# A change to a kernel

A Trainium2 kernel in raw Bass. Each change is traced through the code before it is run; then its result is given, and at the end why.

## The inputs

From the reference program:

~~~python
D_MODEL = 1024
BATCH = 1
SEQ = 256
DEPTH = 1
ATTN_HEAD_DIM = 64
ATTN_HEADS = D_MODEL // ATTN_HEAD_DIM
ATTN_KV_HEADS = ATTN_HEADS // 4
ATTN_GROUP = ATTN_HEADS // ATTN_KV_HEADS
WINDOW = 128
MLSTM_HEADS = 8
MLSTM_V_DIM = D_MODEL // MLSTM_HEADS
MLSTM_QK_DIM = MLSTM_V_DIM // 2
MLSTM_CHUNK = 64
CONV_WIDTH = 4
GATE_SOFTCAP = 15.0
D_FF = ((8 * D_MODEL // 3 + 127) // 128) * 128
FFN_RESIDUAL_WEIGHT = 0.5
NORM_EPS = 1e-6
SZ_AQ = ATTN_HEADS * ATTN_HEAD_DIM
SZ_AK = ATTN_KV_HEADS * ATTN_HEAD_DIM
SZ_AV = ATTN_KV_HEADS * ATTN_HEAD_DIM
SZ_MQ = MLSTM_HEADS * MLSTM_QK_DIM
SZ_MK = MLSTM_HEADS * MLSTM_QK_DIM
SZ_MV = MLSTM_HEADS * MLSTM_V_DIM
SZ_MO = MLSTM_HEADS * MLSTM_V_DIM
SZ_MI = MLSTM_HEADS
SZ_MF = MLSTM_HEADS
SZ_GATES = 2 * D_MODEL
F_OFFSET = SPLIT_POINTS[7]
IN_WIDTH = SPLIT_POINTS[8] + SZ_GATES
MEM_TOKENS = 256
EPS = 1e-6
GLA_HEADS = 4
GLA_DK = 64
GLA_DV = 128
GLA_GATE_RANK = 16
GLA_GATE_NORM = 16.0
GLA_CHUNK = 64
MLA_HEADS = 8
MLA_V = 64
def setup_inputs(seed=0):
    out = dict(first_inputs(seed))
    for name, value in second_inputs(seed + 1).items():
        if name != "x":
            out[name + "_2"] = value
    return out
def setup_inputs(seed=0):
    import zlib
    import numpy as np
    out = dict(_drawn_inputs(seed))
    spreads = {}
    factors = {'attn_sinks': 7.427,
     'mlstm_head_norm': 2.941,
     'norm_mix_2': 3.087,
     'gla_gate_b_2': 2.87,
     'gla_out_norm_2': 7.546,
     'mla_q_a_norm_2': 8.0,
     'mla_kv_a_norm_2': 8.0,
     'mla_q_norm_2': 8.0,
     'mla_k_norm_2': 8.0,
     'norm_xa_2': 8.0,
     'norm_mem_2': 8.0,
     'xa_q_norm_2': 8.0,
     'xa_k_norm_2': 8.0,
     'norm_ffn_2': 13.47,
     'ffn_conv_b_2': 18.749}
    for name, (base, spread) in spreads.items():
        noise = np.random.default_rng([zlib.crc32(name.encode()), seed]).standard_normal(out[name].shape)
        drawn = base * np.exp(spread * noise) if base else spread * noise
        out[name] = __import__('jax').numpy.asarray(drawn.astype(out[name].dtype))
    for name, factor in factors.items():
        out[name] = (out[name] * factor).astype(out[name].dtype)
    return out
~~~

## The kernel

This version passes the check below. Parts that the changes do not touch are left out, as marked.

~~~python
import numpy as np
import concourse.bass as bass
from concourse import mybir
from contextlib import ExitStack
P = 128
T = 256
TB = T // P
D = 1024
DC = D // P
FF = 2816
FC = FF // P
FP = FC // 2
SLAB = 11 * 256
# ... lines 14 to 21 left out
V_FFN1, V_MIX, V_FFN2, V_FINAL, V_MIX2, V_XA, V_MEM, V_FFN3 = 0, 8, 16, 24, 32, 40, 48, 56
# ... lines 23 to 40 left out
def shared_signals():
    kinds = [
        ("norm", ("hi", "lo", "sq", "ps", "ss", "sd", "rc", "sp", "rs"), (4, 4, 4, 3, 1, 1, 1, 1, 1),
# ... lines 44 to 48 left out
    for kind, signals, each, stages in kinds:
        for sig, n in zip(signals, each):
            base = 0
            for st, units in stages:
                found[f"{st}_{sig}"] = (f"{kind}_{sig}", base)
# ... lines 54 to 60 left out
    for sem, order in chains.items():
        base = 0
        for sig, n in order:
            found[sig] = (sem, base)
# ... lines 65 to 85 left out
def build(nc, A, consts, out):
    f32, f32r, i32 = mybir.dt.float32, mybir.dt.float32r, mybir.dt.int32
    ALU, ACT = mybir.AluOpType, mybir.ActivationFunctionType
    MUL, ADD, SUB, MAX, MIN = ALU.mult, ALU.add, ALU.subtract, ALU.max, ALU.min
    SLAB0, ACC0, SLABS = first_numbers()
    ctx = ExitStack()
    with ctx:
        def sb(name, shape, dt=f32, scope=ctx):
            return scope.enter_context(nc.sbuf_tensor(name, shape, dt))
        sems = {}
        def S(name):
            name = SHARED.get(name, (name, 0))[0]
            if name not in sems:
                sems[name] = ctx.enter_context(nc.semaphore("s_" + name))
            return sems[name]
        def signal(name, count):
            return S(name), SHARED.get(name, (name, 0))[1] + count
        raw = sb("raw", [P, 2, SLAB])
# ... lines 104 to 109 stand in the diff
        vec = sb("vec", [P, 256])
        std = sb("std", [P, 512])
        rstd = sb("rstd", [P, 512])
        bav = sb("bav", [P, 256])
        with ExitStack() as sc:
            bmv = sb("bmv", [P, 1024], scope=sc)
# ... lines 116 to 120 left out
        wif = sb("wif", [P, DC, 16])
        walr = sb("walr", [P, DC, 16])
# ... lines 123 to 126 left out
        root = sb("root", [P, 4])
        rcol = sb("rcol", [P, 4])
        g1raw = sb("g1raw", [8, P])
        rope_c = sb("rope_c", [P, T])
        rope_s = sb("rope_s", [P, T])
        rmx = sb("rmx", [P, 2, 4])
# ... lines 133 to 140 stand in the diff
            hh = sb("hh", [P, FC, T], f32r, scope=sc)
            hl = sb("hl", [P, FC, T], f32r, scope=sc)
            sil = sb("sil", [P, 512], scope=sc)
            hid = sb("hid", [P, 512], scope=sc)
            gpad = sb("gpad", [P, 2, T + 2], scope=sc)
            gcv = sb("gcv", [P, 512], scope=sc)
# ... lines 147 to 152 left out
        with ExitStack() as sc:
# ... lines 154 to 176 left out
            with ExitStack() as s2:
                bh = sb("bh", [P, DC, T], f32r, scope=s2)
                bl = sb("bl", [P, DC, T], f32r, scope=s2)
                ch = sb("ch", [P, DC, T], f32r, scope=s2)
                cl = sb("cl", [P, DC, T], f32r, scope=s2)
                mgb = sb("mgb", [P, 512], scope=s2)
                mgs = sb("mgs", [P, 512], scope=s2)
        with ExitStack() as sc:
# ... lines 185 to 218 left out
            with ExitStack() as s1:
                mh = sb("mh", [P, DC, T], f32r, scope=s1)
                ml = sb("ml", [P, DC, T], f32r, scope=s1)
# ... lines 222 to 228 left out
        Q = [ctx.enter_context(nc.psum_tensor(f"part{i}", [P, 512], f32)) for i in range(6)]
# ... lines 230 to 236 left out
        def col(n, lo=0, hi=P):
            return vec[lo:hi, n:n + 1]
        def pairs(t, j):
            return t[:, 2 * j:2 * j + 2, :].rearrange("p c t -> p (c t)")
        def rpair(t, j):
            return t[:, :, :].rearrange("p c t -> p (c t)")[:, bass.ds(j * 512, 512)]
        def f(ap):
            return ap.bitcast(f32)
# ... lines 245 to 250 left out
        def loaded(eng, s, i=0):
            eng.wait_ge(*signal(f"raw{s % 2}", 16 * (s // 2 + 1) + 16 * i))
        def lo_ready(eng, s, i, half):
            eng.wait_ge(*signal("w_lo", 2 * s + half + 1 + 4 * i))
        def slab_used(eng, s, i=0, half=1):
            eng.wait_ge(*signal("w_used", 2 * s + half + 1 + 4 * i))
# ... lines 257 to 278 left out
        def parts(kind, t, slot):
            r = raw[:, slot, :]
# ... lines 281 to 292 left out
        def split_hi(act, s, i=0):
            if s >= SLABS:
                return
            loaded(act, s, i)
            slot = s % 2
            if s in EXTRA:
                slab_used(act, s - 2)
                todo = parts(EXTRA[s], wh, slot)
                for n, (d, r) in enumerate(todo):
                    ins = nc.scalar.activation(d, r, ACT.Copy)
                ins.then_inc(S("w_hi"), 2)
                return
            nk, nw = shape_of(s)
            for half, (a, b) in enumerate(halves(nk)):
                if s >= 2:
                    slab_used(act, s - 2, i, half if shape_of(s - 2) == (nk, nw) and s - 2 not in EXTRA else 1)
                nc.scalar.activation(wh[:, slot, a * nw:b * nw], raw[:, slot, a * nw:b * nw],
                                     ACT.Copy).then_inc(S("w_hi"), 1)
        def split_lo(dve, s, i=0):
            if s >= SLABS:
                return
            slot = s % 2
            if s in EXTRA:
                dve.wait_ge(*signal("w_hi", 2 * s + 2))
                for (d, r), (h, _) in zip(parts(EXTRA[s], wl, slot), parts(EXTRA[s], wh, slot)):
                    ins = nc.vector.tensor_tensor(d, r, f(h), SUB)
                ins.then_inc(S("w_lo"), 2)
                return
            nk, nw = shape_of(s)
            for half, (a, b) in enumerate(halves(nk)):
                dve.wait_ge(*signal("w_hi", 2 * s + half + 1 + 4 * i))
                nc.vector.tensor_tensor(wl[:, slot, a * nw:b * nw], raw[:, slot, a * nw:b * nw],
                                        f(wh[:, slot, a * nw:b * nw]), SUB).then_inc(S("w_lo"), 1)
        block = ctx.enter_context(nc.Block())
# ... lines 327 to 333 stand in the diff
                if s >= 2:
                    sp.wait_ge(*signal("w_lo", 2 * s - 2 + 4 * i))
                nk, nw = shape_of(s)
                if kind == "pe":
                    d = raw[:, s % 2, 0:8 * 160].rearrange("p (k c) -> p k c", k=8)
                elif kind == "uq":
                    d = raw[:, s % 2, 0:1536].rearrange("p (k c) -> p k c", k=2)
                elif kind == "ukv":
                    d = raw[:, s % 2, 0:1024]
                else:
                    d = raw[:, s % 2, 0:nk * nw].rearrange("p (k c) -> p k c", k=nk)
                sp.dma_start(d, src).then_inc(S(f"raw{s % 2}"), 16)
            def many(name, w, first):
                s0, count = SLAB0[name], dict((n, c) for n, c, _ in STAGES)[name]
                def body(i):
                    for r in range(2):
                        load(s0 + r, i, w[:, :, bass.ds(first + i * 512 + r * 256, 256)])
                if count > 2:
                    with sp.Fori(0, count // 2) as i:
# ... lines 353 to 355 left out
            def gains_and_biases():
# ... lines 357 to 361 left out
                for v, name in rows:
                    n = A[name].shape[1] // P
                    todo.append((vraw[v:v + n, 0, :], A[name][0].rearrange("(c p) -> c p", p=P)))
                todo.append((vraw[V_FINAL:V_FINAL + 8, 0, :], A["final_norm"].rearrange("(c p) -> c p", p=P)))
                todo.append((vraw[V_HEAD:V_HEAD + 8, 0, :], A["mlstm_head_norm"][0]))
                b = A["b_in"][0]
                for v, lo, n in ((V_BQ, I_AQ, 10), (V_BMQK, I_MQK, 8), (V_BMO, I_MO, 8), (V_BG, I_G, 16)):
                    todo.append((vraw[v:v + n, 0, :], b[lo:lo + n * P].rearrange("(c p) -> c p", p=P)))
                for v, name in ((V_MLAQ, "mla_q_norm_2"), (V_MLAK, "mla_k_norm_2")):
                    g = A[name]
                    todo += [(vraw[v:v + 1, 0, 0:96], g), (vraw[v:v + 1, 0, 96:112], g[:, 80:96]),
                             (vraw[v:v + 1, 0, 112:128], g[:, 64:80])]
                todo.append((vraw[0:3 * FC, 1, :], A["ffn_conv_w_2"][0].rearrange("j (c p) -> (j c) p", p=P)))
                todo.append((vraw[3 * FC:4 * FC, 1, :], A["ffn_conv_b_2"][0].rearrange("(c p) -> c p", p=P)))
                todo.append((vraw[4 * FC:4 * FC + 32, 1, :], A["mlstm_conv"][0].rearrange("j (c p) -> (j c) p", p=P)))
                for d, s in todo:
                    sp.dma_start(d, s).then_inc(S("vec_in"), 16)
                assert len(todo) == VEC_LOADS
            def feed_forward(up, down, gate_w, up_w, down_w):
                g = gate_w.rearrange("(k p) c -> p k c", p=P)
# ... lines 382 to 388 stand in the diff
                with sp.Fori(1 if s0 == 0 else 0, FP) as i:
                    for r, w in ((0, g), (1, u)):
                        sp.wait_ge(*signal("w_lo", 2 * (s0 + r) - 2 + 4 * i))
                        d = raw[:, (s0 + r) % 2, 0:2048].rearrange("p (k c) -> p k c", k=8)
                        sp.dma_start(d, w[:, :, bass.ds(i * 256, 256)]).then_inc(S(f"raw{(s0 + r) % 2}"), 16)
                d = down_w.rearrange("(k p) c -> p k c", p=P)
                s0 = SLAB0[down]
                with sp.Fori(0, 4) as i:
                    for r in range(2):
                        load(s0 + r, i, d[:, 11 * r:11 * r + 11, bass.ds(i * 256, 256)])
            feed_forward("f1u", "f1d", A["ffn1_w_gate"][0], A["ffn1_w_up"][0], A["ffn1_w_down"][0])
# ... lines 400 to 405 left out
            many("pa", A["w_proj_attn"][0].rearrange("(k p) c -> p k c", p=P), 0)
            many("pm", A["w_proj_mlstm"][0].rearrange("(k p) c -> p k c", p=P), 0)
            many("wo", A["w_out"][0].rearrange("(k p) c -> p k c", p=P), 0)
            feed_forward("f2u", "f2d", A["ffn2_w_gate"][0], A["ffn2_w_up"][0], A["ffn2_w_down"][0])
            s0 = SLAB0["w2"]
            for k, c in enumerate((J_CQ, None, J_Q, J_K, J_V, J_V + 256, J_OG, J_OG + 256)):
                if k == 1:
                    load(s0 + k, 0, win2[:, :, J_CKV:J_CKV + 160], "pe")
                else:
                    load(s0 + k, 0, win2[:, :, c:c + 256])
                if k == 3:
                    sp.wait_ge(*signal("n5_ss", 1))
                    sp.dma_start(memraw[:, :, :], A["mem_2"][0].rearrange("(b p) c -> p b c", p=P)).then_inc(S("mem_in"), 16)
            kv = A["xa_w_kv_2"][0].rearrange("(k p) c -> p k c", p=P)
            load(SLAB0["uq"], 0, A["mla_w_uq_2"][0].rearrange("(k p) c -> p k c", p=P), "uq")
            load(SLAB0["xk0"], 0, kv[:, :, 0:256])
            load(SLAB0["ukv"], 0, A["mla_w_ukv_2"][0], "ukv")
            load(SLAB0["xk1"], 0, kv[:, :, 256:512])
            many("xv", kv, 512)
            many("wo2", A["w_out_2"][0].rearrange("(k p) c -> p k c", p=P), 0)
            many("xq", A["xa_w_q_2"][0].rearrange("(k p) c -> p k c", p=P), 0)
            many("xo", A["xa_w_o_2"][0].rearrange("(k p) c -> p k c", p=P), 0)
            feed_forward("f3u", "f3d", A["ffn_w_gate_2"][0], A["ffn_w_up_2"][0], A["ffn_w_down_2"][0])
            for tb in range(TB):
                sp.wait_ge(*signal("resa", tb + 1))
                sp.wait_ge(*signal("resd", tb + 1))
                sp.dma_start(out[0, tb * P:(tb + 1) * P, :], res[:, tb, :]).then_inc(S("stored"), 16)
            sp.wait_ge(*signal("stored", 16 * TB))
        @block.tensor
        def _(pe):
            mm = nc.tensor.matmul
            def normed_input(st):
                return lambda k: k % 2 == 0 and pe.wait_ge(*signal(st + "_lo", k // 2 + 1))
            def norm_sums(st):
                pe.wait_ge(*signal(st + "_ps", 3))
                if st == "n5":
                    pe.wait_ge(*signal("n5_ps2", 3))
                for c in range(2):
                    for b in range(TB):
                        t = slice(c * T + b * P, c * T + (b + 1) * P)
                        ins = mm(Q[0][:, T + b:T + b + 1], sq[:, 0, t], ones[:, 0:1],
                                 start=c + b == 0, stop=c == 1, skip_group_check=True)
                        if st == "n5":
                            ins = mm(Q[0][:, T + 2 + b:T + 3 + b], xn[:, c, b * P:(b + 1) * P], ones[:, 0:1],
                                     start=False, stop=c == 1, skip_group_check=True)
                ins.then_inc(S(st + "_ss"), 1)
# ... lines 452 to 463 left out
            def product(s, i, nk, n, xh, xl, k0=0, first=True, last=True, tokens=False,
                        before=None):
                o, slot = L[n % 2], s % 2
                for half, (ka, kb) in enumerate(halves(nk)):
                    lo_ready(pe, s, i, half)
                    for k in range(ka, kb):
                        if before is not None:
                            before(k)
                        for m in range(2):
                            dst = o[:, m * T:(m + 1) * T]
                            st = first and k == 0 and m == 0
                            en_ = last and k == nk - 1 and m == 1
                            if tokens:
                                c = slice(k * 256, (k + 1) * 256)
                                t = slice(m * P, (m + 1) * P)
                                xa, xb = xh[:, k0 + k, t], xl[:, k0 + k, t]
                                three = ((xa, wh[:, slot, c]), (xb, wh[:, slot, c]), (xa, wl[:, slot, c]))
                            else:
                                c = slice(k * 256 + m * P, k * 256 + (m + 1) * P)
                                xa, xb = xh[:, k0 + k, :], xl[:, k0 + k, :]
                                three = ((wh[:, slot, c], xa), (wh[:, slot, c], xb), (wl[:, slot, c], xa))
# ... lines 485 to 487 left out
            def opening(name, st, xh, xl, extra=None):
# ... lines 489 to 493 left out
                if extra is not None:
# ... lines 495 to 509 left out
            def feed_forward(up, down, st, then=None):
                s, n = SLAB0[up], ACC0[up]
                opening(up, st, ah, al)
                if then is not None:
                    then()
                with pe.Fori(1, FP) as i:
                    for r in range(2):
                        pe.wait_ge(free_sem(n + r), (n + r - 2) // 2 + 1 + i)
                        product(s + r, i, 8, n + r, ah, al)
                s, n = SLAB0[down], ACC0[down]
                for q in range(4):
                    open_acc(n + q)
                    for r in range(2):
                        if q == 0:
                            pe.wait_ge(*signal(up + "_hl", FP if r else 6))
                        product(s + 2 * q + r, 0, 11, n + q, hh, hl, k0=11 * r, first=r == 0, last=r == 1)
# ... lines 526 to 565 left out
            def head_sums(st, x, heads, bank, o0, first, rows=P):
                for j in range(heads // 2):
                    pe.wait_ge(*signal(st + "_hs", j + 1))
                    for c in range(2):
                        h = 2 * j + c
                        ins = mm(bank[0:8, o0:o0 + T], hot(h, rows), x[0:rows, j, c * T:(c + 1) * T],
                                 start=first and h == 0, stop=h == heads - 1, skip_group_check=True)
                ins.then_inc(S(st + "_ss"), 1)
            def spread(st, o0, heads, banks, wait):
                for j in range(heads // 2):
                    wait(j)
                    for c in range(2):
                        h = 2 * j + c
                        for x in (rh, rl):
                            ins = mm(banks[j % len(banks)][:, c * T:(c + 1) * T], sel(h), x[0:8, o0:o0 + T],
                                     start=c == 0 and x is rh, stop=c == 1 and x is rl, skip_group_check=True)
                    ins.then_inc(S(st + "_sp"), 1)
# ... lines 583 to 598 stand in the diff
                pe.wait_ge(*signal("g1_ok", 1))
                nc.tensor.transpose(Q[4][:, 0:VEC0], vraw[0:VEC0, 0, :], cst[0:VEC0, C_ID:C_ID + VEC0])
                nc.tensor.transpose(Q[4][:, P:P + VEC1], vraw[0:VEC1, 1, :], cst[0:VEC1, C_ID:C_ID + VEC1])\
                    .then_inc(S("vec_ps"), 1)
            feed_forward("f1u", "f1d", "n1", then=gains_in)
            opening("wq", "n2", ah, al)
            s, n = SLAB0["wq"], ACC0["wq"]
            for k in (2, 3):
                open_acc(n + k)
                product(s + k, 0, 8, n + k, ah, al)
            s, n = SLAB0["wkv"], ACC0["wkv"]
            open_acc(n)
            product(s, 0, 8, n, ah, al)
            open_acc(n + 1)
            product(s + 1, 0, 8, n + 1, ah, al, tokens=True)
            def if_products():
                pe.wait_ge(*signal("narrow", 2))
                for b in range(TB):
                    for k in range(DC):
                        ins = mm(Q[5][:, b * 16:(b + 1) * 16], xT[:, k, b * P:(b + 1) * P], wif[:, k, :],
                                 start=k == 0 and b == 0, stop=k == DC - 1, skip_group_check=True)
# ... lines 620 to 648 left out
            for m in range(MIX):
# ... lines 650 to 659 left out
                product(s + m, 0, 8, n + m, ah, al, tokens=4 <= m < 8,
# ... lines 661 to 663 left out
                elif m == 17:
# ... lines 665 to 718 left out
            for k in range(2, 8):
                open_acc(n + k)
                product(s + k, 0, 8, n + k, ah, al, tokens=k in (4, 5), before=mem_rows if k == 6 else None)
                if k == 2:
# ... lines 723 to 725 left out
                    mm(Q[3][:, T:512], ones, sq[:, 3, 0:T], start=False, stop=True, skip_group_check=True).then_inc(S("la_sum"), 1)
# ... lines 727 to 874 left out
            for b in range(TB):
                for g in range(2):
# ... lines 877 to 879 left out
                    for c in range(4):
                        ins = nc.tensor.transpose(Q[2 * b + g][:, c * P:(c + 1) * P],
                                                  xT[:, 4 * g + c, b * P:(b + 1) * P], ident)
                    ins.then_inc(S("res_ps"), 1)
        @block.scalar
        def _(act):
            A_ = nc.scalar.activation
            def norm_parts(st, g, ready, src=xT, xh=ah):
                for j in range(4):
                    ready(act, j)
                    for c in (2 * j, 2 * j + 1):
                        ins = A_(xh[:, c, :], src[:, c, :], ACT.Copy, scale=col(g + c))
                    ins.then_inc(S(st + "_hi"), 1)
                    ins = A_(sq[:, j, :], pairs(src, j), ACT.Square, scale=1.0 / 32)
                    if st == "n5":
                        for c in (2 * j, 2 * j + 1):
                            ins = A_(xn[:, c, :], src[:, c, :], ACT.Square, scale=col(V_FIN32 + c))
                    ins.then_inc(S(st + "_sq"), 1)
# ... lines 898 to 907 left out
            def stage_loop(name, nslabs, evac, st=None):
                s, n = SLAB0[name], ACC0[name]
                def body(i, last):
                    for r in range(2):
                        if last and r == 1:
                            split_hi(act, s + 2 * i + 2)
                        else:
                            split_hi(act, s + r + 1, i)
                        if st is not None and isinstance(i, int) and i + r == 0:
                            norm_root(st)
                        if evac is not None:
                            slab_used(act, s + r, i)
                            evac(i, r)
                looped(act, nslabs // 2, body, peel=st is not None and nslabs > 2)
            def feed_forward(up, down, st, conv=False, then=None):
                s, n = SLAB0[up], ACC0[up]
                def body(i, last):
                    if last:
                        split_hi(act, s + 2 * i + 2)
                    else:
                        split_hi(act, s + 2, i)
# ... lines 929 to 934 left out
                    if last:
                        split_hi(act, s + 2 * i + 3)
                    else:
                        split_hi(act, s + 3, i)
                    acc_freed(act, n + 1, i)
                    A_(rpair(hh, i), hid[:, :], ACT.Copy).then_inc(S(up + "_hh"), 1)
                    if then is not None and isinstance(i, int) and i == 0:
                        then()
                split_hi(act, s + 1)
                norm_root(st)
                looped(act, FP, body, peel=then is not None)
                s = SLAB0[down]
                for q in range(4):
                    if q > 0:
                        split_hi(act, s + 2 * q + 1)
                    split_hi(act, s + 2 * q + 2)
            def attention(st, units, prob, probT, sinks=False):
                def exps(u):
                    for h in range(4):
                        act.wait_ge(*signal(st + "_mx", 4 * u + h + 1))
                        w = units[u] * P
                        A_(prob[:, u % 2, h, 0:w], prob[:, u % 2, h, 0:w], ACT.Exp, bias=rmx[:, u % 2, h:h + 1],
                           scale=-1.0, accum_out=rsm[:, u % 2, h:h + 1]).then_inc(S(st + "_ex"), 1)
# ... lines 958 to 960 left out
                def transposed(u):
# ... lines 962 to 964 left out
                    for b in range(units[u]):
                        ins = A_(probT[:, b, :], Q[2 + b][:, :], ACT.Copy)
                    ins.then_inc(S(st + "_pt"), 1)
                return exps, transposed
            def in_turn(units, exps, transposed):
                exps(0)
                for u in range(units):
# ... lines 972 to 983 stand in the diff
                act.dma_start(dst, src).then_inc(S("small_in"), 16)
            small(bav[:, :], A["b_in"][:, I_AV:I_AV + 256].broadcast_to([P, 256]))
            small(bmv[:, :], A["b_in"][:, I_MV:I_MV + 1024].broadcast_to([P, 1024]))
            small(nsink[:, 0:16], A["attn_sinks"].broadcast_to([P, 16]))
            small(posi[:, :], A["positions_2"].broadcast_to([P, T]))
            small(wif[:, :, :], win[:, :, I_MI:I_MI + 16])
            small(walr[:, :, :], win2[:, :, J_ALR:J_ALR + 16])
            small(w2g[:, :], A["gla_gate_w2_2"][0])
            small(bif[:, 0:1], A["b_in"][0, I_MI:I_MI + 8].rearrange("(p a) -> p a", a=1))
            small(bif[:, 1:2], A["b_in"][0, I_MI + 8:I_MI + 16].rearrange("(p a) -> p a", a=1))
            act.wait_ge(*signal("consts", 16))
            def sines():
                act.wait_ge(*signal("angles", 1))
                A_(rope_c[64:P, :], rope_c[64:P, :], ACT.Sin)
                A_(rope_s[64:P, :], rope_s[64:P, :], ACT.Sin).then_inc(S("sines"), 1)
            feed_forward("f1u", "f1d", "n1", then=sines)
            norm_parts("n2", V_MIX, from_accs("f1d"))
            stage_loop("wq", 4, None, st="n2")
            stage_loop("wkv", 2, None)
            def sigmoid(m):
                name, v, dst, k = ("wmo", V_BMO, sigo, m - 8) if m < 12 else ("wg", V_BG, gate, m - 12)
                acc_freed(act, ACC0[name] + k)
                for half in range(2):
                    c = 2 * k + half
                    ins = A_(dst[:, c, :], stmp[:, k % 2, half * T:(half + 1) * T], ACT.Sigmoid, bias=col(v + c))
                ins.then_inc(S("sig"), 1)
            exps, transposed = attention("at", [1, 2] * 4, prob1, probT1, sinks=True)
            s_mix = SLAB0["wmqk"]
            for m in range(MIX):
                u, odd = divmod(m, 2)
                split_hi(act, s_mix + m + 1)
# ... lines 1015 to 1020 left out
                if m == 1:
                    act.wait_ge(*signal("if_T", 1))
                    act.wait_ge(*signal("if_b", 1))
                    A_(ti[:, 0:T], Q[4][0:8, 0:T], ACT.Tanh, bias=bif[:, 2:3], scale=1.0 / 15)
                    A_(ti[:, T:512], Q[4][0:8, T:512], ACT.Tanh, bias=bif[:, 3:4], scale=1.0 / 15).then_inc(S("if_use"), 1)
                    act.wait_ge(*signal("if_use", 1))
                    A_(lse[:, :], ti[:, T:512], ACT.Exp, scale=-15.0).then_inc(S("m_e"), 1)
                    act.wait_ge(*signal("m_e", 1))
                    A_(lse[:, :], lse[:, :], ACT.Ln, bias=1.0).then_inc(S("m_e"), 1)
                elif m == 17:
# ... lines 1031 to 1034 left out
                elif m == 18:
                    act.wait_ge(*signal("m_gm", 1))
                    A_(en[:, :], gm[:, :], ACT.Exp).then_inc(S("m_en"), 1)
            def m_weights(j):
                act.wait_ge(*signal("m_D", 4 * j + 4))
                v = wm[:, 2 * j:2 * j + 2, :]
                A_(v, v, ACT.Exp, scale=-1.0).then_inc(S("m_w"), 1)
# ... lines 1042 to 1044 left out
            for j in range(4):
                act.wait_ge(*signal("at_yo", 2 * j + 2))
                A_(pairs(ah, j), pairs(aq, j), ACT.Copy).then_inc(S("at_hi"), 1)
# ... lines 1048 to 1051 left out
            split_hi(act, s + 1)
            split_hi(act, s + 2)
            for j in range(4):
                act.wait_ge(*signal("m_nu", j + 1))
                A_(sq[:, j, :], pairs(xn, j), ACT.Square).then_inc(S("m_hs"), 1)
            split_hi(act, s + 3)
            act.wait_ge(*signal("m_v", 1))
            A_(gm[:, :], gm[:, :], ACT.Sqrt, bias=eps[0:8, :]).then_inc(S("m_sd"), 1)
            split_hi(act, s + 4)
            for j in range(4):
                act.wait_ge(*signal("mo_y", j + 1))
                A_(pairs(bh, j), pairs(xn, j), ACT.Copy).then_inc(S("mo_hi"), 1)
            s = SLAB0["pm"]
            for k in range(4):
                split_hi(act, s + k + 1)
                act.wait_ge(*signal("mg", k + 1))
                A_(pairs(ch, k), mgs[:, :], ACT.Copy).then_inc(S("mg_hi"), 1)
            stage_loop("wo", 4, None)
            norm_parts("n3", V_FFN2, from_accs("wo"))
            feed_forward("f2u", "f2d", "n3")
            norm_parts("n5", V_MIX2, from_accs("f2d"))
            s, n = SLAB0["w2"], ACC0["w2"]
            for k in range(8):
                split_hi(act, s + k + 1)
                if k == 0:
                    norm_root("n5")
                elif k == 2:
                    acc_freed(act, n)
                    A_(sq[:, 2, :], pairs(cq, 0), ACT.Square).then_inc(S("la_sq"), 1)
                    acc_freed(act, n + 1)
                    A_(sq[:, 3, 0:T], ckv[:, :], ACT.Square).then_inc(S("la_sq"), 1)
                    A_(kr[64:96, 1, :], kpe[64:96, :], ACT.Square).then_inc(S("kpe_sq"), 1)
                elif k == 3:
                    act.wait_ge(*signal("la_sum", 1))
                    A_(sq[:, 0, 0:T], Q[3][:, 0:T], ACT.Sqrt, bias=eps, scale=1.0 / 256)
                    A_(sq[:, 0, T:512], Q[3][:, T:512], ACT.Sqrt, bias=eps, scale=1.0 / P).then_inc(S("la_sd"), 1)
                elif k == 4:
                    act.wait_ge(*signal("la_n", 3))
                    A_(cqh[:, 0:2, :], cq[:, :, :], ACT.Copy).then_inc(S("la_hi"), 1)
                    A_(cqh[:, 2, :], ckv[:, :], ACT.Copy).then_inc(S("la_hi"), 1)
                elif k == 5:
# ... lines 1093 to 1095 left out
                    A_(lg[:, :], lg[:, :], ACT.Exp, scale=-1.0).then_inc(S("gl_l"), 1)
                    act.wait_ge(*signal("gl_l", 2))
                    A_(lg[:, :], lg[:, :], ACT.Ln, bias=1.0).then_inc(S("gl_l"), 1)
                elif k == 6:
# ... lines 1100 to 1102 left out
                    A_(lg[:, :], cum[:, :], ACT.Exp, scale=1.0 / 16).then_inc(S("gl_e"), 1)
                    act.wait_ge(*signal("gl_e", 1))
                    act.wait_ge(*signal("gl_d", 1))
                    A_(cum[:, :], cum[:, :], ACT.Exp, scale=-1.0 / 16).then_inc(S("gl_e"), 1)
                    A_(zg[:, :], zg[:, :], ACT.Exp, scale=-1.0 / 16).then_inc(S("gl_e"), 1)
                elif k == 7:
                    acc_freed(act, n + 6)
                    A_(pairs(sog, 0), stmp[:, 0, :], ACT.Silu).then_inc(S("sog"), 1)
            slab_used(act, s + 7)
            split_hi(act, SLAB0["xk0"])
            for j in range(4):
# ... lines 1114 to 1117 left out
                A_(sq[:, j, :], Q[2 + j][:, :], ACT.Square, scale=1.0 / 32).then_inc(S("n7_sq"), 1)
            acc_freed(act, n + 7)
            A_(pairs(sog, 1), stmp[:, 1, :], ACT.Silu).then_inc(S("sog"), 1)
# ... lines 1121 to 1128 left out
            A_(ketok[:, :, :].rearrange("p b c -> p (b c)"), Q[1][:, :], ACT.Copy).then_inc(S("gl_ketok"), 1)
            for j in range(4):
                acc_freed(act, ACC0["ukv"] + j)
                A_(xn[0:64, 2 * j:2 * j + 2, :], kh[0:64, 2 * j:2 * j + 2, :], ACT.Square).then_inc(S("mk_hs"), 1)
            norm_root("n7")
            act.wait_ge(*signal("mk_ss", 1))
            A_(r8[:, :], Q[4][0:8, :], ACT.Sqrt, bias=eps[0:8, :], scale=1.0 / 96).then_inc(S("ml_sd"), 1)
            split_hi(act, SLAB0["xv"])
            split_hi(act, SLAB0["xv"] + 1)
            for j in range(2):
                act.wait_ge(*signal("gl_or", 1))
                A_(sq[:, j, :], pairs(xn, j), ACT.Square).then_inc(S("gl_hs"), 1)
            act.wait_ge(*signal("gl_ss", 1))
            A_(gs8[:, 0:T], Q[3][0:8, 0:T], ACT.Sqrt, bias=eps[0:8, :], scale=1.0 / P).then_inc(S("gl_sd"), 1)
# ... lines 1143 to 1151 left out
            for j in range(2):
                act.wait_ge(*signal("go_y", j + 1))
                A_(pairs(ah, j), pairs(xn, j), ACT.Copy).then_inc(S("go_hi"), 1)
# ... lines 1155 to 1157 left out
            for j in range(2):
                act.wait_ge(*signal("ml_yo", 2 * j + 2))
                A_(pairs(ah, 2 + j), pairs(xn, 2 + j), ACT.Copy).then_inc(S("lo_hi"), 1)
# ... lines 1161 to 1166 left out
            for j in range(4):
                if j < 2:
                    acc_freed(act, ACC0["xq"] + j)
                A_(sq[:, j, :], pairs(xq, j), ACT.Square).then_inc(S("xx_hs"), 1)
            act.wait_ge(*signal("xx_ss", 1))
            A_(sx8[:, 0:T], Q[1][0:8, 0:T], ACT.Sqrt, bias=eps[0:8, :], scale=1.0 / P).then_inc(S("xx_sd"), 1)
            in_turn(2, *attention("xa", [2, 2], prob3, probT3))
            for j in range(2):
                act.wait_ge(*signal("xa_yo", 2))
                A_(pairs(mh, j), pairs(xn, j), ACT.Copy).then_inc(S("xo_hi"), 1)
# ... lines 1177 to 1179 left out
            for k in range(2):
                act.wait_ge(*signal("res_ps", 2 * k + 1))
                A_(res[:, k, 0:512], Q[2 * k][:, :], ACT.Copy).then_inc(S("resa"), 1)
        @block.vector
        def _(dve):
# ... lines 1185 to 1190 left out
            def row_parts(r, sig, o0=0):
                n = r.shape[1]
                link(V.tensor_copy(rh[:, o0:o0 + n], r))
                V.tensor_tensor(rl[:, o0:o0 + n], r, f(rh[:, o0:o0 + n]), SUB).then_inc(S(sig), 1)
            def norm_lows(st, g, src=xT, xh=ah, xl=al):
                for j in range(4):
                    dve.wait_ge(*signal(st + "_hi", j + 1))
                    for c in (2 * j, 2 * j + 1):
                        ins = V.scalar_tensor_tensor(xl[:, c, :], src[:, c, :], col(g + c), f(xh[:, c, :]), MUL, SUB)
                    ins.then_inc(S(st + "_lo"), 1)
# ... lines 1201 to 1220 left out
            def stage_loop(name, nslabs, evac, st=None):
                s, n = SLAB0[name], ACC0[name]
                def body(i, last):
                    for r in range(2):
# ... lines 1225 to 1228 left out
                        if st is not None and isinstance(i, int) and i + r == 0:
                            norm_factor(st)
                        evac(i, r)
                looped(dve, nslabs // 2, body, peel=st is not None and nslabs > 2)
            def feed_forward(up, down, st, conv=False, then=None):
                s, n = SLAB0[up], ACC0[up]
                def body(i, last):
# ... lines 1236 to 1251 left out
                    if last:
                        split_lo(dve, s + 2 * i + 2)
                    else:
                        split_lo(dve, s + 2, i)
# ... lines 1256 to 1258 left out
                    if last:
                        split_lo(dve, s + 2 * i + 3)
                    else:
                        split_lo(dve, s + 3, i)
                    dve.wait_ge(*signal(up + "_hh", i + 1))
                    V.tensor_tensor(rpair(hl, i), hid[:, :], f(rpair(hh, i)), SUB).then_inc(S(up + "_hl"), 1)
                    if then is not None and isinstance(i, int) and i == 0:
                        then()
                split_lo(dve, s + 1)
                norm_factor(st)
                looped(dve, FP, body, peel=then is not None)
                s, n = SLAB0[down], ACC0[down]
                for q in range(4):
                    if q > 0:
                        split_lo(dve, s + 2 * q + 1)
                    split_lo(dve, s + 2 * q + 2)
                    slab_used(dve, s + 2 * q + 1)
                    V.scalar_tensor_tensor(pairs(xT, q), L[(n + q) % 2][:, :], 1.0 if conv else 0.5, pairs(xT, q),
                                           MUL, ADD).then_inc(free_sem(n + q), 1)
            def add_to_x(name, s, n):
                def evac(i, r):
                    slab_used(dve, s + r, i)
                    V.tensor_tensor(rpair(xT, i * 2 + r), L[(n + r) % 2][:, :], rpair(xT, i * 2 + r), ADD)\
                        .then_inc(free_sem(n + r), 1)
                return evac
            def attention(st, units, prob, scale, mask, yout, sink=None):
                def maxima(u):
# ... lines 1286 to 1289 left out
                    for h in range(4):
                        V.tensor_tensor_reduce(out=prob[:, u % 2, h, 0:w], in0=Q[h % 2][:, (h // 2) * 256:(h // 2) * 256 + w],
                                               in1=mask(units[u]), scale=-scale, scalar=sink(u, h) if sink else 3.0e38,
                                               op0=ADD, op1=MIN, accum_out=rmx[:, u % 2, h:h + 1]).then_inc(S(st + "_mx"), 1)
                    if sink:
                        dve.wait_ge(*signal(st + "_mx", 4 * u + 4))
                        g = u // 2
                        V.tensor_tensor(rs2[:, u % 2, :], rmx[:, u % 2, :], nsink[:, 4 * g:4 * g + 4], SUB)\
# ... lines 1298 to 1315 left out
                    if u + 1 < units:
                        maxima(u + 1)
                    divide(u)
                    if u >= 1:
                        leave(u - 1)
                leave(units - 1)
            dve.wait_ge(*signal("ident", 16))
# ... lines 1323 to 1335 stand in the diff
                link(V.tensor_copy(vec[:, P:P + VEC1], Q[4][:, P:P + VEC1]))
                V.tensor_scalar(vec[:, V_FIN32:V_FIN32 + 8], vec[:, V_FINAL:V_FINAL + 8], 1.0 / 32, None, MUL)
                link(V.tensor_tensor(vec[:, V_MIX2:V_MIX2 + 8], vec[:, V_MIX2:V_MIX2 + 8], vec[:, V_FINAL:V_FINAL + 8], MUL))
                dve.wait_ge(*signal("small_in", 16 * SMALL_LOADS))
                for w, g in ((wif, V_MIX), (walr, V_MIX2)):
                    gc = vec[:, g:g + 8].rearrange("p (c a) -> p c a", a=1).broadcast_to([P, 8, 16])
# ... lines 1342 to 1344 left out
                R = slice(64, P)
# ... lines 1346 to 1353 left out
                link(V.tensor_scalar(turn[R, :], turn[R, :], MAGIC, None, SUB))
# ... lines 1355 to 1358 left out
                link(V.tensor_tensor(quarter[R, :], quarter[R, :], tmpr[R, :], SUB))
# ... lines 1360 to 1362 left out
            feed_forward("f1u", "f1d", "n1", then=narrow_inputs)
            norm_lows("n2", V_MIX)
# ... lines 1365 to 1367 left out
            def with_bias(name, dst, v):
                def evac(i, r):
# ... lines 1370 to 1372 left out
                    for m in range(2):
                        ins = V.tensor_scalar(dst(k)[:, m, :], dst(k)[:, m, :], col(v + 2 * k + m), None, ADD)
                    ins.then_inc(S("biased"), 1)
                return evac
            def straight(name, nslabs, evac, st=None):
                for k in range(nslabs):
                    split_lo(dve, SLAB0[name] + k + 1)
                    if k == 0 and st is not None:
# ... lines 1381 to 1384 left out
            split_lo(dve, s + 1)
            scaled_out("wkv", 0, two_t(stmp[:, 0, :]))
            acc_freed(dve, n)
            for c in range(2):
                for e in range(2):
                    for to in range(2):
                        ins = V.tensor_scalar(akd[64 * to:64 * to + 64, 2 * c + e, :],
                                              stmp[64 * e:64 * e + 64, 0, c * T:(c + 1) * T],
                                              col(V_BK + c, 64 * e, 64 * e + 64), None, ADD)
            ins.then_inc(S("keys"), 1)
            split_lo(dve, s + 2)
# ... lines 1396 to 1416 left out
            def for_sigmoid(m):
                name, k = ("wmo", m - 8) if m < 12 else ("wg", m - 12)
                if m >= 10:
                    dve.wait_ge(*signal("sig", m - 9))
                scaled_out(name, k, two_t(stmp[:, k % 2, :]))
            def conv(c):
                part = std[:, (c % 2) * T:(c % 2 + 1) * T]
                for j in range(4):
                    x, w = pad[:, c, j:j + T], col(V_MCONV + j * 8 + c)
# ... lines 1426 to 1431 left out
            def m_gates():
# ... lines 1433 to 1439 left out
                V.tensor_tensor(gm[:, :], Gc[:, :], Mx[:, :], SUB).then_inc(S("m_gm"), 1)
            def m_exponents(heads):
                for h in heads:
                    dve.wait_ge(*signal("mm_sp", h // 2 + 1))
                    for b in range(TB):
                        a = acol[:, b, h:h + 1]
                        V.tensor_scalar(wm[:, h, b * 256:b * 256 + T - b * P], Q[h // 2][:, (h % 2) * T + b * P:(h % 2) * T + T],
                                        a, a, MAX, SUB).then_inc(S("m_D"), 1)
# ... lines 1448 to 1496 left out
            dve.wait_ge(*signal("sig", 12))
# ... lines 1498 to 1501 left out
            for j in range(4):
                dve.wait_ge(*signal("m_num", 2 * j + 2))
                V.tensor_copy(pairs(xn, j), Q[j][:, :]).then_inc(S("m_nu"), 1)
# ... lines 1505 to 1531 left out
            for k in range(4):
# ... lines 1533 to 1535 left out
                V.tensor_tensor(mgb[:, :], L[n % 2][:, :], pairs(gate, 4 + k), MUL).then_inc(free_sem(n), 1)
                acc_freed(dve, n)
                V.tensor_tensor(mgs[:, :], mgb[:, :], pairs(gate, k), ADD).then_inc(S("mg"), 1)
                dve.wait_ge(*signal("mg_hi", k + 1))
                V.tensor_tensor(pairs(cl, k), mgs[:, :], f(pairs(ch, k)), SUB).then_inc(S("mg_lo"), 1)
# ... lines 1541 to 1547 left out
            for k in range(8):
# ... lines 1549 to 1554 left out
                elif k == 4:
                    dve.wait_ge(*signal("la_sd", 1))
                    link(V.reciprocal(sq[:, 1, :], sq[:, 0, :]))
                    for c in range(2):
                        V.scalar_tensor_tensor(cq[:, c, :], cq[:, c, :], col(V_QA + c), sq[:, 1, 0:T], MUL, MUL).then_inc(S("la_n"), 1)
                    V.scalar_tensor_tensor(ckv[:, :], ckv[:, :], col(V_KVA), sq[:, 1, T:512], MUL, MUL).then_inc(S("la_n"), 1)
                elif k == 5:
# ... lines 1562 to 1566 left out
                    V.tensor_tensor(cql[:, 0:2, :], cq[:, :, :], f(cqh[:, 0:2, :]), SUB).then_inc(S("la_lo"), 2)
                    V.tensor_tensor(cql[:, 2, :], ckv[:, :], f(cqh[:, 2, :]), SUB).then_inc(S("la_lo"), 1)
# ... lines 1569 to 1604 left out
            def query_out(j):
# ... lines 1606 to 1610 left out
                V.tensor_copy(pairs(qh, j), L[(n_ + j) % 2][:, :]).then_inc(free_sem(n_ + j), 1)
# ... lines 1612 to 1633 left out
            V.tensor_copy(pairs(xq, 2), L[ACC0["xk0"] % 2][:, :]).then_inc(free_sem(ACC0["xk0"]), 1)
# ... lines 1635 to 1685 left out
            for part, t, g, banks in (("mqf", qh, col(V_MLAQ), Q[1:3]), ("mkf", kh, gk1[0:96, :], (Q[4], Q[0]))):
                if part == "mkf":
                    dve.wait_ge(*signal("k_fill", 1))
                for j in range(4):
                    dve.wait_ge(*signal(part + "_sp", j + 1))
                    rows = P if part == "mqf" else 96
                    V.scalar_tensor_tensor(t[0:rows, 2 * j:2 * j + 2, :], t[0:rows, 2 * j:2 * j + 2, :], g,
                                           two_t(banks[j % 2][0:rows, :]), MUL, MUL).then_inc(S(part + "_use"), 1)
# ... lines 1694 to 1732 left out
            for j in range(2):
                dve.wait_ge(*signal("gf_sp", j + 1))
                link(V.tensor_tensor(pairs(xn, j), (Q[5], Q[4])[j][:, :], pairs(xn, j), MUL))
                V.scalar_tensor_tensor(pairs(xn, j), pairs(xn, j), col(V_GLA), pairs(sog, j), MUL, MUL).then_inc(S("go_y"), 1)
# ... lines 1737 to 1783 left out
        def _(pool):
            G = nc.gpsimd
            def norm_pairs(st):
                for j in range(1, 4):
# ... lines 1788 to 1790 left out
                    G.tensor_tensor(sq[:, 0, :], sq[:, 0, :], sq[:, j, :], ADD).then_inc(S(st + "_ps"), 1)
                    if st == "n5":
                        if j > 1:
                            pool.wait_ge(*signal("n5_ps2", j - 1))
                        G.tensor_tensor(pairs(xn, 0), pairs(xn, 0), pairs(xn, j), ADD).then_inc(S("n5_ps2"), 1)
# ... lines 1796 to 1830 left out
def kernel(**inputs):
# ... lines 1832 to 1834 left out
    arrays, A = {}, {}
    for name, a in inputs.items():
        a = np.ascontiguousarray(a)
        arrays[f"in_{name}"] = a
        A[name] = nc.dram_tensor(f"in_{name}", a.shape, mybir.dt.from_np(a.dtype), kind="ExternalInput").ap()
# ... lines 1840 to 1846 left out
~~~

## The check

Each version is built for the chip and then run in the instruction-level simulator with its race detector on. The run must end, and the outputs must be finite and agree with the reference within bounds. A version can fail by a data race, a semaphore race, a deadlock, NaN or inf, wrong values, a read of memory that it has not written, or a refusal by the build. The simulator fills memory that was never written with NaN and refuses most reads of bytes that still belong to an earlier tile.

## Change 1, to the kernel above

~~~diff
--- before.py
+++ after.py
@@ -104,6 +104,8 @@
         wh = sb("wh", [P, 2, SLAB], f32r)
         wl = sb("wl", [P, 2, SLAB], f32r)
         xT = sb("xT", [P, DC, T])
+        ah = sb("ah", [P, DC, T], f32r)
+        al = sb("al", [P, DC, T], f32r)
         xn = sb("xn", [P, DC, T])
         sq = sb("sq", [P, 4, 512])
         cst = sb("cst", [P, C_ALL])
@@ -133,8 +135,6 @@
         rsm = sb("rsm", [P, 2, 4])
         rs2 = sb("rs2", [P, 2, 4])
         rin = sb("rin", [P, 2, 4])
-        ah = sb("ah", [P, DC, T], f32r)
-        al = sb("al", [P, DC, T], f32r)
         with ExitStack() as sc:
             xraw = sb("xraw", [P, TB, D], scope=sc)
         with ExitStack() as sc:
@@ -327,7 +327,20 @@
         @block.sync
         def _(sp):
             sp.dma_start(cst[:, 0:256], consts[:, 0:256]).then_inc(S("ident"), 16)
-            sp.dma_start(xraw[:, :, :], A["x"][0].rearrange("(b p) c -> p b c", p=P)).then_inc(S("x_in"), 16)
+            gate_cols = A["ffn1_w_gate"][0].rearrange("(k p) c -> p k c", p=P)
+            x_rows = A["x"][0].rearrange("(b p) c -> p b c", p=P)
+            def x_quarter(j):
+                sp.dma_start(xraw[:, :, j * 256:(j + 1) * 256], x_rows[:, :, j * 256:(j + 1) * 256])\
+                    .then_inc(S(f"x_in{j}"), 16)
+            def first_half(h, sig):
+                sp.dma_start(raw[:, 0, h * 1024:(h + 1) * 1024].rearrange("p (k c) -> p k c", k=4),
+                             gate_cols[:, 4 * h:4 * h + 4, 0:256]).then_inc(S(sig), 16)
+            x_quarter(0)
+            x_quarter(1)
+            first_half(0, "first")
+            x_quarter(2)
+            x_quarter(3)
+            first_half(1, "raw0")
             win = A["w_in"][0].rearrange("(k p) c -> p k c", p=P)
             win2 = A["w_in_2"][0].rearrange("(k p) c -> p k c", p=P)
             def load(s, i, src, kind=None):
@@ -382,7 +395,6 @@
                 u = up_w.rearrange("(k p) c -> p k c", p=P)
                 s0 = SLAB0[up]
                 if s0 == 0:
-                    load(0, 0, g[:, :, 0:256])
                     load(1, 0, u[:, :, 0:256])
                     sp.dma_start(cst[:, 256:C_ALL], consts[:, 256:C_ALL]).then_inc(S("consts"), 16)
                     gains_and_biases()
@@ -583,16 +595,17 @@
             pe.wait_ge(*signal("ident", 16))
             pe.wait_ge(*signal("g1_in", 16))
             nc.tensor.transpose(Q[4][:, 0:8], g1raw[0:8, :], cst[0:8, C_ID:C_ID + 8]).then_inc(S("g1_ps"), 1)
-            pe.wait_ge(*signal("x_in", 16))
-            def transpose_in(src, st, banks=Q[0:4]):
+            def transpose_in(src, st, banks=Q[0:4], arrived=None):
                 for j in range(4):
+                    if arrived is not None:
+                        pe.wait_ge(*signal(f"{arrived}{j}", 16))
                     for c in range(2):
                         for b in range(TB):
                             o = (c * TB + b) * P
                             k = 2 * j + c
                             ins = nc.tensor.transpose(banks[j][:, o:o + P], src[:, b, k * P:(k + 1) * P], ident)
                     ins.then_inc(S(st), 1)
-            transpose_in(xraw, "x_ps")
+            transpose_in(xraw, "x_ps", arrived="x_in")
             def gains_in():
                 pe.wait_ge(*signal("consts", 16))
                 pe.wait_ge(*signal("vec_in", 16 * VEC_LOADS))
@@ -972,12 +985,27 @@
                     if u + 1 < units:
                         exps(u + 1)
                     transposed(u)
-            def x_ready(e, j):
-                e.wait_ge(*signal("x_ok", j + 1))
+            def first_hi(half):
+                if half == 0:
+                    act.wait_ge(*signal("first", 16))
+                else:
+                    loaded(act, 0)
+                c = slice(half * 1024, (half + 1) * 1024)
+                A_(wh[:, 0, c], raw[:, 0, c], ACT.Copy).then_inc(S("w_hi"), 1)
             act.dma_start(g1raw[:, :], A["ffn1_norm"][0].rearrange("(c p) -> c p", p=P)).then_inc(S("g1_in"), 16)
-            split_hi(act, 0)
             act.wait_ge(*signal("g1_ok", 1))
-            norm_parts("n1", V_FFN1, x_ready)
+            for j in range(4):
+                act.wait_ge(*signal("x_ps", j + 1))
+                for c in range(2):
+                    ins = A_(ah[:, 2 * j + c, :], Q[j][:, c * T:(c + 1) * T], ACT.Copy, scale=col(V_FFN1 + 2 * j + c))
+                ins.then_inc(S("n1_hi"), 1)
+                if j % 2 == 1:
+                    first_hi(j // 2)
+            for j in range(4):
+                act.wait_ge(*signal("n1_lo", j + 1))
+                A_(sq[:, j, :], Q[j][:, :], ACT.Square, scale=1.0 / 32).then_inc(S("n1_sq"), 1)
+            for j in range(4):
+                A_(pairs(xT, j), Q[j][:, :], ACT.Copy).then_inc(S("x_ok"), 1)
             win = A["w_in"][0].rearrange("(k p) c -> p k c", p=P)
             win2 = A["w_in_2"][0].rearrange("(k p) c -> p k c", p=P)
             def small(dst, src):
@@ -1323,13 +1351,19 @@
             V.tensor_copy(idr[:, :], cst[0:8, C_ID:C_ID + 8]).then_inc(S("idr"), 1)
             dve.wait_ge(*signal("g1_ps", 1))
             V.tensor_copy(vec[:, 0:8], Q[4][:, 0:8]).then_inc(S("g1_ok"), 1)
+            dve.wait_ge(*signal("g1_ok", 1))
+            def first_lo(half):
+                dve.wait_ge(*signal("w_hi", half + 1))
+                c = slice(half * 1024, (half + 1) * 1024)
+                V.tensor_tensor(wl[:, 0, c], raw[:, 0, c], f(wh[:, 0, c]), SUB).then_inc(S("w_lo"), 1)
             for j in range(4):
-                dve.wait_ge(*signal("x_ps", j + 1))
-                V.tensor_copy(pairs(xT, j), Q[j][:, :]).then_inc(S("x_ok"), 1)
-            dve.wait_ge(*signal("g1_ok", 1))
-            dve.wait_ge(*signal("x_ok", 4))
-            split_lo(dve, 0)
-            norm_lows("n1", V_FFN1)
+                dve.wait_ge(*signal("n1_hi", j + 1))
+                for c in range(2):
+                    k = 2 * j + c
+                    ins = V.scalar_tensor_tensor(al[:, k, :], Q[j][:, c * T:(c + 1) * T], col(V_FFN1 + k), f(ah[:, k, :]), MUL, SUB)
+                ins.then_inc(S("n1_lo"), 1)
+                if j % 2 == 1:
+                    first_lo(j // 2)
             def narrow_inputs():
                 dve.wait_ge(*signal("vec_ps", 1))
                 V.tensor_copy(vec[:, 8:VEC0], Q[4][:, 8:VEC0])
~~~

### Trace

1. The diff, hunk by hunk.
- `ah`, `al` move from after `rin` to after `xT`: 8192 bytes per partition each.
- SP: the one `x_in` load becomes `x_in0..3`. Slab 0 arrives in two halves, signalled by `first` and `raw0`.
- SP `feed_forward`: `load(0, 0, ...)` is removed.
- PE: one wait becomes a wait per quarter, before the transposes into Q[0..3].
- ACT: reads Q[j] three times (scaled copy to `ah`, Square to `sq`, Copy to `xT`). It gains `first_hi` and loses `x_ready`, `split_hi(act, 0)` and `norm_parts("n1")`.
- DVE: loses the Q[j] to `xT` copies, the `x_ok` wait, `split_lo` and `norm_lows`. It gains `al` from Q[j] and `first_lo`.

2. Allocation. The two tensors total 16384 bytes and stay persistent, so `xraw` and later scopes start at the same offset in a stack layout. Tensors between the two places move up by 16384. Could the closed `bmv` scope now reach something else? Lines 116 to 120 and 123 to 126 are left out, so its end cannot be formed; the persistent total is unchanged. No printed line shows a new overlap.

3. x loads. Quarter j covers columns 256j to 256j+255 of both row blocks. PE group j reads k = 2j and 2j+1, columns 256j to 256j+255. It waits for 16 on `x_in{j}`, one DMA per semaphore. For j=0 that is 0:256, for j=3 it is 768:1024. Each byte is written before its read.

4. Slab 0. `first_half(0)` fills raw[0:1024] with k 0..3, and `first_half(1)` fills 1024:2048 with k 4..7. ACT waits `first` >= 16 for half 0 and `raw0` >= 16 for half 1. Only one increment has reached `raw0` by then. The next load into slot 0, s=2, waits w_lo >= 2, and the second `first_lo` gives that value. The count for `raw0` is still 16 per slab: slab 2 waits for 32. These waits close the question of a mixed count.

5. Split signals. `first_hi(0)` gives w_hi=1 and `first_hi(1)` gives 2. `first_lo` waits for 1, then 2, and raises w_lo to 1, then 2. `lo_ready` asks for 1 and 2 for slab 0. The two-half split agrees with `halves(8)`, and columns k*256 for k=4 begin at 1024.

6. Does the interleaving hang? ACT order: hi0, hi1, first_hi(0), hi2, hi3, first_hi(1), then squares. DVE order: lo0, lo1, first_lo(0), lo2, lo3, first_lo(1). DVE waits only on earlier ACT work. ACT waits on `n1_lo` only in the squares, after both splits. The SP initial loads wait on nothing. There is no cycle.

7. Operands. ACT reads PSUM and takes a [P,1] scale. DVE has one PSUM tensor, one SBUF tensor and an SBUF pointer scalar; the Trainium skill's PSUM page allows one tensor input from PSUM. Both writes are 4-byte. `vec` is written under `g1_ok`, which both engines wait for.

8. Bank sharing between ACT and DVE. DVE reads Q[j] after `n1_hi` j+1, when ACT's two copies of that bank are complete. ACT returns to Q[j] after `n1_lo` j+1. At j=0, DVE is on Q[0] while ACT is on Q[1]; at j=3, ACT may square Q[0] while DVE is on Q[3]. No bank is shared at one time. PE had finished Q[j] before `x_ps` j+1.

9. Who waits for the last ACT reads? The copies `A_(pairs(xT, j), Q[j][:, :], ACT.Copy).then_inc(S("x_ok"), 1)` come after all four squares. The removed waits are ACT's `x_ready` and DVE's `x_ok` >= 4. No printed line now waits on `x_ok`. The `xT` consumers in f1d come much later, through ACT's `f1u_hh`, so `xT` itself is not the concern.

10. The next PE write to Q[0] is in `norm_sums("n1")`: `mm(Q[0][:, T + b:T + b + 1], sq[:, 0, t], ones[:, 0:1], ...)`. Its printed guard is `pe.wait_ge(*signal(st + "_ps", 3))`. Pool's third add needs the fourth `n1_sq`, which ACT gives before it begins Q[0] to `xT`. Thus n1_ps=3 proves that the squares ended and says nothing of the copies. Previously `xT` was complete before `n1_hi`, so n1_ps=3 covered Q[0]; it no longer does.

11. Does another edge cover it? `opening` calls `product` for slabs 0 and 1 around `norm_sums`. Slab 0 needs w_lo=2 and n1_lo=4, and both rest only on ACT work before the copies. Slab 1 needs w_hi from `split_hi(act, s + 1)`, which ACT issues after the copies, so it would close the gap if it preceded the sums. The body of `opening` is left out. ACT's `norm_root` follows slab 1's split, which does not fix where PE puts the sums. The printed PE wait supplies no edge.

12. Consequence. PE would write columns 256 and 257 of Q[0] unordered with ACT's full-bank read. The Trainium skill's PSUM page says a TensorE write with a ScalarE read in one bank and quadrant is a collision and the hardware does not arbitrate. Pool's final 512-wide add may delay PE past the copy, but timing is not an order.

13. Shared semaphores. `x_ok` moves its increments from DVE to ACT. Whether it sits in a chain is in left-out lines 54 to 60; nothing printed shows it.

14. Weighing. Loads, slab halves, operands and the ACT/DVE exchange close. What stays open is the Q[0] read into `xT` against the `norm_sums` write, whose only printed guard comes from earlier ACT work. The forecast is a data race on that bank, with real doubt because slab 1's product may stand before the sums.

Verdict before the run: it fails with a data race (chance of passing: 42 in 100).

### Result

The version failed with a data race.

~~~text
PsumBankConflict: PSUM bank conflict (core 0): PE WRITE(part0) and the earlier Activation READ(part0) both use PSUM bank 2, partitions 0-31, and nothing orders them: the earlier instruction is Activation instruction #16 and engine PE is only synchronized with Activation instructions through #15.
Prior Instruction I-6488 : ACT Activation out=[dt.float32@xT_set:[[2048, 128], [1, 512]]] in=[dt.float32@part0_set:[[512, 128], [1, 512]], 0, 1, 0] func=ActivationFunctionType.Copy  update:S[s_x_ok]++1
Current Instruction I-607 :  PE Matmult wait:S[s_norm_ps]>=3 out=[dt.float32@part0_set+256:[[512, 128], [1, 1]]] in=[dt.float32@cst_set+128:[[1347, 128], [1, 1]], dt.float32@sq_set:[[2048, 128], [1, 128]]] start_tensor_calc=True stop_tensor_calc=False tile_size=(128, 128) tile_position=(0, 0) 
~~~

## Trying a fix

Steps 9 to 12 found this fault: the matmul into `part0_set+256` waits only `s_norm_ps` >= 3, so PE knows Activation through #15, while #16 is the `x_ok` copy of Q[0] into `xT`. PE needs an `x_ok` wait before the sums; a count of 4 also frees Q[1] to Q[3].

~~~diff
--- before.py
+++ after.py
@@ -451,4 +451,6 @@
             def norm_sums(st):
                 pe.wait_ge(*signal(st + "_ps", 3))
+                if st == "n1":
+                    pe.wait_ge(*signal("x_ok", 4))
                 if st == "n5":
                     pe.wait_ge(*signal("n5_ps2", 3))
~~~

The fourth `x_ok` increment follows all four ACT copies, so every full-bank read ends before PE writes Q[0]. ACT reaches the copies after waiting only for `n1_lo` and earlier work, none of which needs `norm_sums`, so no cycle forms. No space or count changes. The remaining risk is a fault the first one hid, likely in the moved `ah` and `al` against left-out allocations, or in left-out lines of `opening`; it seems small. Chance of passing: 86 in 100.

The patched version passed the check.

The check reported no race once PE waits for `x_ok`; the patched version was not run on a chip. The patch cures the fault but adds more order than the reported pair needs: a count of 1 covers the Q[0] copy. Waiting for 4 gives up the overlap of the sums with the copies of Q[1] to Q[3]. Nothing of the change is undone.

## Why change 1 failed

The deciding rule is in the Trainium skill's PSUM page: two engines in one bank and quadrant need an ordering, and the chip does not arbitrate. Before the change, DVE's copy raised `x_ok`, `x_ready` held ACT's norm work for it, and `n1_sq` and `n1_ps` carried that order to PE. A chip is exposed to a collision error and wrong reads, although Pool's last add may outlast the copy (not run).

The trace in hindsight. Step 10 decided it, and steps 9 and 12 hold with it. Step 10 rested partly on Pool's left-out wait, which "through #15" supports. Step 11 left the body of `opening` open: the result settles that no edge through slab 1 precedes the sums. On step 13's doubt over `x_ok` sharing, the message shows the semaphore under its own name, `s_x_ok`, and the patched run reported nothing on it; lines 54 to 60 stay left out. Step 2's left-out tensors and the ACT/DVE exchange of step 8 caused no report in the patched version, which keeps both.

To carry over. When a copy out of a PSUM bank moves to another engine or behind the increment that used to imply it, check that the next access to that bank and quadrant by another engine is ordered after that copy, by its own wait or through a chain of waits.
